# A change to a kernel

A Trainium2 kernel in Tile. Each change is traced through the code before it is run; then its result is given, and at the end why.

## The inputs

From the reference program:

~~~python
D_MODEL = 1024
BATCH = 1
SEQ = 256
DEPTH = 1
D_MIX = D_MODEL
C_CONV = D_MIX // 4
C_POOL = D_MIX // 4
C_ATTN = D_MIX - C_CONV - C_POOL
DIFF_HEADS = 4
DIFF_HEAD_DIM = C_ATTN // (2 * DIFF_HEADS)
CONV_WIDTH = 31
POOL_WINDOWS = (2, 4, 8, 16)
POOL_GROUP = C_POOL // len(POOL_WINDOWS)
N_IN = 2 * C_CONV + C_POOL + 3 * C_ATTN
N_EXPERT_GROUPS = 4
EXPERTS_PER_GROUP = 4
N_EXPERTS = N_EXPERT_GROUPS * EXPERTS_PER_GROUP
D_EXPERT = D_MODEL // 4
MOE_TOP_K = 2
ATTN_BLOCK = 128
NORM_EPS = 1e-6
DEPTH_2 = 2
HEAD_DIM = 64
A_Q_HEADS = 8
A_KV_HEADS = 2
WINDOW = 128
B_HEADS = 8
WIN_ROWS = 8
WIN_COLS = 16
QCOLS = 16
KCOLS = QCOLS + WIN_COLS
C_Q_HEADS = 8
C_KV_HEADS = 2
A_Q = A_Q_HEADS * HEAD_DIM
A_KV = A_KV_HEADS * HEAD_DIM
B_W = B_HEADS * HEAD_DIM
C_Q = C_Q_HEADS * HEAD_DIM
C_KV = C_KV_HEADS * HEAD_DIM
BRANCH_WIDTH = A_Q
N_BRANCH = 3
IN_SIZES = (A_Q, A_KV, A_KV, B_W, B_W, B_W, C_Q, C_KV, C_KV, N_BRANCH * D_MODEL)
D_FF = 2816
META = 16
BLOCK = 128
def setup_inputs(seed=0):
    out = dict(first_inputs(seed))
    for name, value in second_inputs(seed + 1).items():
        if name != "x":
            out[name + "_2"] = value
    return out
def setup_inputs(seed=0):
    import zlib
    import numpy as np
    out = dict(_drawn_inputs(seed))
    spreads = {}
    factors = {'conv_b': 3.695,
     'conv_ln_g': 4.726,
     'conv_ln_b': 7.047,
     'conv_pw_b': 3.74,
     'pool_scale': 3.844,
     'q_norm_g': 4.844,
     'k_norm_g': 4.341,
     'router_g_b': 8.0,
     'router_e_b': 8.0,
     'ffn1_norm_2': 6.122,
     'mix_norm_2': 8.0,
     'sink_a_2': 8.0,
     'rpb_b_2': 6.469,
     'qnorm_c_2': 8.0,
     'knorm_c_2': 8.0,
     'ffn2_norm_2': 6.295,
     'final_norm_2': 2.726}
    for name, (base, spread) in spreads.items():
        noise = np.random.default_rng([zlib.crc32(name.encode()), seed]).standard_normal(out[name].shape)
        drawn = base * np.exp(spread * noise) if base else spread * noise
        out[name] = __import__('jax').numpy.asarray(drawn.astype(out[name].dtype))
    for name, factor in factors.items():
        out[name] = (out[name] * factor).astype(out[name].dtype)
    return out
~~~

## The kernel

This version passes the check below. Parts that the changes do not touch are left out, as marked.

~~~python
from contextlib import ExitStack
import numpy as np
import concourse.bass as bass
from concourse import mybir
F32 = mybir.dt.float32
F32R = mybir.dt.float32r
I32 = mybir.dt.int32
AF = mybir.ActivationFunctionType
ALU = mybir.AluOpType
AX = mybir.AxisListType
PSUM = bass.MemoryType.PSUM
D = 1024
KC = 8
S = 256
META = 16
T = S + META
# ... lines 17 to 22 left out
HD = 64
RSQRT_MAGIC = float(0x5F3759DF)
LAM_INIT = 0.8 - 0.6 * float(np.exp(0.0))
# ... lines 26 to 28 left out
def order(ms, kc, first):
    out = [(k, m) for k in range(kc) for m in ms[:first]]
    for m in ms[first:]:
        out += [(k, m) for k in range(kc)]
    return out
FFN_IN_MS = [m for c in range(FC) for m in (c, FC + c)]
Z_MS = (
    [("ka", 0), ("qa", 0), ("va", 0), ("qa", 1), ("qa", 2), ("qa", 3)]
    + [(n, i) for i in range(4) for n in ("kb", "qb", "vb")]
    + [("g", m) for m in range(4)]
    + [("kc", 0), ("qc", 0), ("qc", 1), ("qc", 2), ("qc", 3), ("vc", 0)]
    + [("g", m) for m in range(4, 24)]
# ... lines 41 to 46 stand in the diff
        out += [("in", e)] if e < 16 else []
        out += [("down", e - 1)] if e else []
    return out
def z_columns():
    pair = lambda o, i: np.concatenate([np.arange(o + 64 * h, o + 64 * h + 64) for h in (i, i + 4)])
    run = lambda o, i: np.arange(o + 128 * i, o + 128 * i + 128)
    qa, ka, va, qb, kb, vb, qc, kc, vc, g = np.cumsum([0, 512, 128, 128, 512, 512, 512, 512, 128, 128])
    out = []
    for n, i in Z_MS:
        if n in ("qa", "qc"):
            out.append(pair(qa if n == "qa" else qc, i))
        else:
# ... lines 59 to 65 stand in the diff
    return out
def section_starts():
    out, t = {}, 0
    for n, c in sections():
# ... lines 70 to 73 left out
def cut(w, plan, rows=None, cols=None):
    kc, nm = w.shape[0] // 128, w.shape[1] // 128
    t = w.reshape(kc, 128, nm, 128).transpose(0, 2, 1, 3)
    return t[[k for k, m in plan], [m for k, m in plan]]
def lay_stream(i):
    st = section_starts()
    n_units = -(-st["end"] // UNIT)
    out = np.zeros((n_units, 128, UNIT, 128), np.float32)
    def put(name, tiles):
        t0, o = st[name], 0
        while o < len(tiles):
            u, s = divmod(t0 + o, UNIT)
            n = min(UNIT - s, len(tiles) - o)
            out[u, :, s:s + n] = tiles[o:o + n].transpose(1, 0, 2)
            o += n
    w1 = i["w_in"][0]
    plan = order(range(14), KC, 4)
    put("w1a", cut(w1, [(k, W1_COL[m]) for k, m in plan]))
    put("w1v", cut(w1, [(k, m) for k in range(KC) for m in range(14, 18)]))
    put("pw", cut(i["conv_pw_w"][0], order(range(2), 2, 0)))
    pool = np.zeros((2, 128, 128), np.float32)
    for g in range(4):
# ... lines 96 to 102 stand in the diff
            w = np.concatenate([i["w_gate"][0, e], i["w_up"][0, e]], 1)
            parts.append(cut(w, [(k, m) for k in range(KC) for m in range(4)]))
        else:
            parts.append(cut(i["w_down"][0, e], [(f, m) for f in range(2) for m in range(8)]))
    put("moe", np.concatenate(parts))
    cols = np.concatenate(z_columns())
    hp = np.concatenate([np.arange(64 * h, 64 * h + 64) for c in range(4) for h in (c, c + 4)])
    for l in range(2):
        for f in (1, 2):
            put(f"f{f}i{l}", cut(i[f"ffn{f}_w_in_2"][l], order(FFN_IN_MS, KC, 4)))
            put(f"f{f}o{l}", cut(i[f"ffn{f}_w_out_2"][l], order(range(8), FC, 0)))
        put(f"z{l}", cut(i["w_in_2"][l][:, cols], order(range(len(Z_MS)), KC, 4)))
# ... lines 115 to 125 left out
def lay_params(i):
    parts, at = [], 0
    def add(name, a):
        nonlocal at
        PARAMS[name] = (at, a.shape[1])
        parts.append(a)
        at += a.shape[1]
# ... lines 133 to 149 left out
    lam = np.zeros((128, 4), np.float32)
# ... lines 151 to 166 left out
def shared_tables():
    out = {}
    def add(name, a):
        out[name] = np.asarray(a)
# ... lines 171 to 204 left out
    half = np.zeros((128, 2))
# ... lines 206 to 212 left out
    sel = np.zeros((10, 5, 128))
# ... lines 214 to 218 left out
def block1_tables():
# ... lines 220 to 222 left out
        for qc in range(2):
# ... lines 224 to 229 left out
    sel = np.zeros((16, 8, 128))
    for c in range(8):
        for r in range(2):
            sel[2 * c + r, c, 64 * r:64 * r + 64] = 1
    out["sel"] = sel.reshape(16, 1024)
    return out
def moe_tables():
    return {
        "down": np.broadcast_to(np.arange(N_GROUPS, 0, -1)[None], (128, N_GROUPS)),
# ... lines 239 to 245 stand in the diff
    for _name, _a in _set.items():
        TABLES[_name] = (_at, _a.shape[1])
        _at += _a.shape[1]
def lay_tables(which):
    out = np.zeros((128, sum(a.shape[1] for a in TABLE_SETS[which].values())), np.float32)
    for name, a in TABLE_SETS[which].items():
        o, n = TABLES[name]
        out[:a.shape[0], o:o + n] = a
    return out
class Stream:
    def __init__(self, nc, src, first, last, wraw, wh, wl, depth, ahead):
        self.nc, self.src, self.depth, self.ahead = nc, src, depth, ahead
        self.wraw, self.wh, self.wl = wraw, wh, wl
# ... lines 259 to 261 left out
        self.raw, self.parts = {}, {}
    def load_to(self, n):
        while self.loaded < n and self.loaded * UNIT < self.last:
            t = self.wraw.tile([128, UNIT * 128], F32, name="raw")
            self.nc.sync.dma_start(t, self.src[self.loaded])
            self.raw[self.loaded] = t
            self.loaded += 1
# ... lines 269 to 296 left out
class Weave:
    def __init__(self):
        self.now, self.due = 0, []
    def after(self, ticks, fn):
        self.due.append((self.now + ticks, fn))
# ... lines 302 to 309 left out
    def run(self, fill, events, first, last):
        done = 0
        for _ in fill:
            self.tick()
            if self.now >= first:
                want = len(events) * (self.now + 1 - first) / (last - first)
                while done < min(len(events), int(want)) and events[done]():
                    done += 1
        while done < len(events) or self.due:
            if done < len(events) and events[done]():
                done += 1
            self.tick()
class Kernel:
    def __init__(self, ctx, tc, a):
# ... lines 324 to 326 left out
        self.const = pool("const", 1)
        self.act = pool("act", 1)
        self.tmp = pool("tmp", 2)
        self.tiny = pool("tiny", 4)
        self.mm = pool("mm", 4, space=PSUM)
        self.ps = pool("ps", 1, space=PSUM)
        self.starts = section_starts()
        self.stream = Stream(self.nc, a["stream"], 0, self.starts["end"], pool("wraw", 4), pool("wh", 9), pool("wl", 8), 4, 6)
# ... lines 335 to 347 stand in the diff
            nc.vector.tensor_scalar(self.nsink[:, 9 * l + 8:9 * l + 9], self.param(f"sinkm{l}"), -1.0, None, op0=ALU.mult)
    def weight(self, t):
        h, l = self.stream.chunk(t // CHUNK)
        s = slice(t % CHUNK * 128, t % CHUNK * 128 + 128)
        return h[:, s], l[:, s]
    def weight4(self, t):
        return self.stream.chunk(t // CHUNK)
    def mm_w(self, out, xh, xl, wh, wl, start, stop):
        mm = self.nc.tensor.matmul
        mm(out, xl, wh, start=start, stop=False)
        mm(out, xh, wh, start=False, stop=False)
        mm(out, xh, wl, start=False, stop=stop)
    def mm3(self, out, t, xh, xl, start, stop):
        h, l = self.weight(t)
        mm = self.nc.tensor.matmul
        mm(out, h, xl, start=start, stop=False)
        mm(out, h, xh, start=False, stop=False)
        mm(out, l, xh, start=False, stop=stop)
    def linear(self, name, plan, kc, xh, xl, n, evac, at=0, every=0):
        t = self.starts[name] + at
        acc, seen = {}, {}
        for i, (k, m) in enumerate(plan):
            w = n(m) if callable(n) else n
            if m not in acc:
                acc[m] = self.mm.tile([128, T], F32, name="acc")[:, :w]
                seen[m] = 0
            self.mm3(acc[m], t, xh(k)[:, :w], xl(k)[:, :w], seen[m] == 0, seen[m] == kc - 1)
            t += 1
            seen[m] += 1
            if seen[m] == kc:
                evac(m, acc.pop(m))
                if not every:
                    yield m
            if every and (i + 1) % every == 0:
# ... lines 382 to 388 stand in the diff
    def rsqrt(self, src, shape, mul, name):
        v = self.nc.vector
        a = self.tiny.tile(shape, F32, name=name + "a", tag="rs_a")
        y = self.tiny.tile(shape, F32, name=name + "y", tag="rs_y")
        h = self.tiny.tile(shape, F32, name=name + "h", tag="rs_h")
        t = self.tiny.tile(shape, F32, name=name + "t", tag="rs_t")
        v.tensor_scalar(a, src, mul, EPS, op0=ALU.mult, op1=ALU.add)
        v.tensor_scalar(y.bitcast(I32), a.bitcast(I32), -0.5, RSQRT_MAGIC, op0=ALU.mult, op1=ALU.add)
        v.tensor_scalar(h, a, -0.5, None, op0=ALU.mult)
        for _ in range(3):
            v.tensor_mul(t, y, y)
            v.tensor_mul(t, t, h)
            v.scalar_tensor_tensor(y, t, 1.5, y, op0=ALU.add, op1=ALU.mult)
        return y
    def norm_chunk(self, k, n, gain):
# ... lines 404 to 406 left out
        xh, xl = self.cur
# ... lines 408 to 412 left out
    def square_chunk(self, k, n):
        nc = self.nc
        x = self.X[:, k, :n]
        if k == 0:
            self.sq = self.tmp.tile([128, T], F32, name="sqacc", bufs=1)[:, :n]
# ... lines 418 to 427 left out
            nc.tensor.matmul(p[:, j:j + 1], self.sq[:, c:c + 128], self.table("ones")[:, :1], start=True, stop=True)
        w = len(cuts)
        return self.rsqrt(p[:, :w], [128, w], 1.0 / D, "nr")
    def spread(self, y, n):
        nc = self.nc
        dg = self.tmp.tile([128, T], F32, name="dg", tag="sq1")
        ident = self.table("ident")
        for j in range(2):
            nc.vector.tensor_scalar(dg[:, 128 * j:128 * j + 128], ident, y[:, j:j + 1], None, op0=ALU.mult)
        if n > S:
            nc.vector.tensor_scalar(dg[:, S:T], ident[:, 112:128], y[:, 2:3], None, op0=ALU.mult)
        b = self.ps.tile([128, 512], F32, name="pb", tag="t", bufs=2)[:, :n]
        nc.tensor.matmul(b, self.table("ones"), dg[:, :n], start=True, stop=True)
        return b
    def norm_rows(self, n):
        self.rtok = self.norm_tok(n)
# ... lines 444 to 446 left out
    def new_parts(self):
        self.cur = tuple(self.act.tile([128, KC, T], F32R, name=n) for n in ("xh", "xl"))
    def ffn(self, f, l, n, gain, n_next):
        nc = self.nc
        xh, xl = self.cur
# ... lines 452 to 455 left out
        def evac(m, p):
# ... lines 457 to 459 left out
                g = self.tmp.tile([128, T], F32, name="t2")[:, :n]
# ... lines 461 to 470 left out
        for _ in self.linear(f"f{f}i{l}", order(FFN_IN_MS, KC, 4), KC, lambda k: xh[:, k, :n], lambda k: xl[:, k, :n], n, evac):
# ... lines 472 to 479 left out
        for _ in self.linear(f"f{f}o{l}", order(range(8), FC, 0), FC, lambda k: ah[:, k, :n], lambda k: al[:, k, :n], n, evac2):
            pass
    def block2(self, first=False):
        nc = self.nc
        with ExitStack() as ctx:
# ... lines 485 to 492 left out
            for l in range(2):
                n = T if l == 0 else S
                self.ffn(1, l, T, f"mix_norm{l}", T)
                Mixer(self, l, n, *self.cur).run(lambda k: self.norm_chunk(k, n, f"ffn2_norm{l}"))
                self.ffn(2, l, n, "ffn1_norm1" if l == 0 else None, n)
            rb = self.norm_rows(S)
            out = self.act.tile([128, KC, S], F32, name="out", tag="xh")
            for k in range(KC):
                nc.vector.scalar_tensor_tensor(out[:, k], self.X[:, k, :S], self.param("final_norm", k), rb,
# ... lines 502 to 504 left out
class Block1:
    def __init__(self, K):
        self.K, self.nc = K, K.nc
    def run(self):
# ... lines 509 to 519 stand in the diff
        return self.p1.tile(shape, dt, name=name)
# ... lines 521 to 541 stand in the diff
        nc.tensor.matmul(p[:, :2], K.table("ones"), self.prod, start=True, stop=True)
        e = self.one([128, 2], "lam_e")
        nc.scalar.activation(e, p[:, :2], AF.Exp)
        self.nlam = self.one([128, 1], "nlam")
        nc.vector.scalar_tensor_tensor(self.nlam, e[:, 1:2], -LAM_INIT, e[:, 0:1], op0=ALU.add, op1=ALU.subtract)
# ... lines 547 to 555 stand in the diff
        self.cv = [self.one([128, S], f"cv{c}") for c in range(2)]
# ... lines 557 to 572 stand in the diff
            h, l = K.weight4(t + 4 * k)
# ... lines 574 to 584 stand in the diff
        kind, i = W1_KIND[m]
        if kind == "a":
            self.av[i] = z = K.tmp.tile([128, T], F32, name="t3")[:, :S]
            nc.vector.scalar_tensor_tensor(z, p, 0.5, rb, op0=ALU.mult, op1=ALU.mult)
        elif kind == "ag":
# ... lines 590 to 596 stand in the diff
            nc.vector.tensor_mul(z[:, 16:], p, rb)
            self.pool_mix(i, z)
# ... lines 599 to 628 stand in the diff
        d = K.tmp.tile([128, T], F32, name="t4")[:, :S]
        cur, w = z, 1
        sums = []
        while w < (4 if c == 0 else 16):
            nxt = self.p2.tile([128, 16 + S], F32, name=f"win{w}", bufs=1)
            g.memset(nxt[:, :16], 0.0)
            g.tensor_add(nxt[:, 16:], cur[:, 16:], cur[:, 16 - w:16 + S - w])
            cur, w = nxt, 2 * w
            sums.append(nxt)
        inv = self.table("count")[:, S * c:S * c + S]
# ... lines 639 to 643 left out
    def two(self, key, x):
        K, nc = self.K, self.nc
        h = self.one([128, S], f"{key[0]}{key[1]}h", F32R)
        l = self.one([128, S], f"{key[0]}{key[1]}l", F32R)
        nc.scalar.activation(h, x, AF.Copy)
        nc.vector.tensor_sub(l, x, h.bitcast(F32))
        self.qk[key] = h, l
    def conv_steps(self):
        K, nc = self.K, self.nc
        for j in range(31):
            for c in range(2):
                y, u = self.cv[c], self.u[c][:, j:j + S]
                w = K.param("conv_w", 31 * c + j)
                if j == 0:
                    nc.vector.tensor_scalar(y, u, w, K.param("conv_b", c), op0=ALU.mult, op1=ALU.add)
                else:
                    nc.vector.scalar_tensor_tensor(y, u, w, y, op0=ALU.mult, op1=ALU.add)
# ... lines 661 to 688 stand in the diff
        nc.scalar.activation(h, p, AF.Identity, scale=scale, bias=bias)
        if isinstance(bias, float):
# ... lines 691 to 749 stand in the diff
        mx = K.tiny.tile([128, 2], F32, name="m")
        sm = K.tiny.tile([128, 2], F32, name="s")
        for m in range(2):
            nc.vector.tensor_tensor_reduce(out=P[:, m, :w], in0=sc[:, m, :w], in1=self.table(f"alibi{h}{qc}"), scale=-1.0,
# ... lines 754 to 759 stand in the diff
        nc.vector.tensor_scalar(P[:, 0, :w], P[:, 0, :w], r[:, 0:1], None, op0=ALU.mult)
        nc.vector.scalar_tensor_tensor(P[:, 0, :w], P[:, 1, :w], r[:, 1:2], P[:, 0, :w], op0=ALU.mult, op1=ALU.add)
        self.st[qc, h] = P
    def turn(self, qc, h):
        K, nc = self.K, self.nc
        P = self.st[qc, h]
        p = K.ps.tile([128, 512], F32, name="pt", tag="t", bufs=2)
        w = 128 * (qc + 1)
        for c in range(qc + 1):
            nc.tensor.transpose(p[:, 128 * c:128 * c + 128], P[:, 0, 128 * c:128 * c + 128], K.table("ident"))
        t = self.p2.tile([128, S], F32, name="PT1")
        nc.scalar.activation(t[:, :w], p[:, :w], AF.Copy)
        self.st[qc, h] = t
    def pv(self, qc, h):
        K, nc = self.K, self.nc
        t = self.st[qc, h]
        p = K.ps.tile([128, 512], F32, name="po", tag="t", bufs=2)
        for c in range(qc + 1):
            nc.tensor.matmul(p[:, :128], t[:, 128 * c:128 * c + 128], self.v[:, c, 128 * h:128 * h + 128], start=c == 0, stop=c == qc)
        if h == 0:
            self.osb = self.p2.tile([128, 4, 128], F32, name="osb")
            self.oss = self.p2.tile([128, 4], F32, name="oss")
        nc.vector.tensor_copy(self.osb[:, h], p[:, :128])
        j = K.tmp.tile([128, T], F32, name="t2")
        nc.scalar.activation(j[:, :128], p[:, :128], AF.Square, accum_out=self.oss[:, h:h + 1])
# ... lines 785 to 794 stand in the diff
        if k == 0:
            self.xg = self.pm.tile([128, KC, S], F32, name="xg")
        nc.vector.tensor_scalar(self.xg[:, k], K.X[:, k, :S], K.param("ffn_norm_g", k), None, op0=ALU.mult)
        K.square_chunk(k, S)
    def moe(self):
        K, nc = self.K, self.nc
        ident = K.table("ident")
        r = K.norm_tok(S)
        self.hh = self.one([128, 2, D], "hh", F32R)
        self.hlo = self.one([128, 2, D], "hlo", F32R)
        lg = K.ps.tile([128, 512], F32, name="lg", tag="t", bufs=2)
        for j in range(2):
            for k in range(KC):
                nc.tensor.matmul(lg[:, 20 * j:20 * j + 20], self.xg[:, k, 128 * j:128 * j + 128], self.rw[:, k], start=k == 0, stop=k == KC - 1)
# ... lines 809 to 813 left out
                p = K.mm.tile([128, 512], F32, name="acc")
# ... lines 815 to 821 left out
        self.experts(after=lambda k: K.norm_chunk(k, T, "ffn1_norm0"))
    def first_max(self, x, w, name):
        K, nc = self.K, self.nc
# ... lines 825 to 840 left out
    def route(self, logits):
        K, nc = self.K, self.nc
# ... lines 843 to 858 left out
        tmp = t("tmp", [128, 2, 4])
# ... lines 860 to 879 left out
        o2, p2 = self.first_max(rest, 4, "e2")
# ... lines 881 to 889 left out
        v.tensor_tensor(o2, o2, bc(p2, 4), op=ALU.mult)
        v.tensor_add(self.gates, self.gates, o2)
        p = K.ps.tile([128, 512], F32, name="rk", tag="t", bufs=2)
        nc.tensor.matmul(p[:, 0:4], self.table("before"), self.oh[:, 0], start=True, stop=True)
        nc.tensor.matmul(p[:, 4:8], self.table("before"), self.oh[:, 1], start=True, stop=False)
        nc.tensor.matmul(p[:, 4:8], K.table("ones"), self.oh[:, 0], start=False, stop=True)
        for j in range(2):
            nc.tensor.matmul(p[:, 8:12], K.table("ones"), self.oh[:, j], start=j == 0, stop=j == 1)
# ... lines 898 to 905 left out
        K, nc = self.K, self.nc
# ... lines 907 to 918 left out
                p = K.mm.tile([128, 512], F32, name="acc")
# ... lines 920 to 928 left out
        p = K.ps.tile([128, 512], F32, name="pt", tag="t", bufs=2)
        for j in range(2):
            nc.tensor.transpose(p[:, 128 * j:128 * j + 128], ohf[:, j], K.table("ident"))
# ... lines 932 to 938 left out
    def gate_up(self, e, src, t):
        K, nc = self.K, self.nc
        (xh, xl), _, gw = src
        acc = K.mm.tile([128, 512], F32, name="acc")
# ... lines 943 to 950 left out
        K, nc = self.K, self.nc
        p = K.ps.tile([128, 512], F32, name="pt", tag="t", bufs=2)
        for f in range(2):
            nc.tensor.transpose(p[:, 128 * f:128 * f + 128], s[:, 128 * f:128 * f + 128], K.table("ident"))
# ... lines 955 to 960 left out
        K = self.K
# ... lines 962 to 968 left out
        K, nc = self.K, self.nc
# ... lines 970 to 986 left out
    def experts(self, base=0, after=lambda k: None):
        K = self.K
# ... lines 989 to 992 left out
        for e in range(17):
# ... lines 994 to 996 left out
            if pend is not None:
                pe, at, psrc = pend
                if pe % 4 == 0:
                    acc = K.ps.tile([128, 2, 512], F32, name="sc")
# ... lines 1001 to 1018 left out
        K, nc = self.K, self.nc
# ... lines 1020 to 1028 left out
class Mixer:
    def __init__(self, K, l, n, xh, xl):
        self.K, self.nc, self.l, self.n, self.xh, self.xl = K, K.nc, l, n, xh, xl
        self.final = set()
        self.z, self.bias, self.mp, self.mpm = {}, {}, {}, {}
    def run(self, after):
        K, nc, l, n = self.K, self.nc, self.l, self.n
        self.gates = K.big.tile([128, 24, T], F32, name="gates", tag="bigA")
        ob = K.big.tile([128, 24, T], F32R, name="ob", tag="bigB")
        self.oh, self.ol = ob[:, :12], ob[:, 12:]
        self.rb = K.norm_rows(T)
        self.ssq = None
        self.weave = Weave()
        self.after = self.weave.after
        first = 14 if n == T else 10
        self.weave.run(self.fillers(), self.events(), first, 2 * len(Z_MS) + 8)
        self.finish(after)
    def fillers(self):
        K = self.K
        width = lambda m: self.n if Z_MS[m][0] in ("qa", "qb", "qc", "g") else T
        yield from K.linear(f"z{self.l}", order(range(len(Z_MS)), KC, 4), KC, lambda k: self.xh[:, k], lambda k: self.xl[:, k],
                            width, self.evac, every=4)
        for b in range(2):
            yield from self.up(b)
    def evac(self, m, p):
        K, nc = self.K, self.nc
        kind, i = Z_MS[m]
# ... lines 1056 to 1062 left out
        if kind in ("qb", "kb"):
            z = K.kvb.tile([128, T], F32, name="z" + kind)
        elif kind in ("va", "vb", "vc"):
# ... lines 1066 to 1069 left out
        if kind in ("qa", "qb"):
# ... lines 1071 to 1074 left out
        if kind in ("qa", "ka"):
# ... lines 1076 to 1079 left out
        elif kind in ("vb", "va", "vc"):
            self.values(kind, i, z)
        elif kind in ("qb", "kb"):
            self.final.add((kind, i))
        else:
            s = K.tmp.tile([128, T], F32, name="t2")[:, :w]
# ... lines 1086 to 1088 left out
        K, nc = self.K, self.nc
# ... lines 1090 to 1103 left out
    def values(self, kind, i, z):
        K, nc = self.K, self.nc
# ... lines 1106 to 1110 left out
        ident = K.table("ident")
# ... lines 1112 to 1116 left out
            p = K.ps.tile([128, 512], F32, name="pv", tag="t", bufs=2)
# ... lines 1118 to 1120 left out
        def meta():
            p = K.ps.tile([128, 512], F32, name="pw", tag="t", bufs=2)
# ... lines 1123 to 1126 left out
    def head_squares(self, kind, i, s):
        K, nc = self.K, self.nc
        w = s.shape[1]
        if self.ssq is None:
            self.ssq = K.tiny.tile([128, 3, 10], F32, name="ssq")
# ... lines 1132 to 1134 left out
        p = K.ps.tile([128, 512], F32, name="ph", tag="t", bufs=2)
        cuts = [0, 128] if w == S else [0, 128, T - 128]
        for j, o in enumerate(cuts):
            nc.tensor.matmul(p[:, 2 * j:2 * j + 2], s[:, o:o + 128], K.table("half"), start=True, stop=True)
# ... lines 1139 to 1142 left out
    def norm_c(self):
        K, nc = self.K, self.nc
        y = K.rsqrt(self.ssq, [128, 3, 10], 1.0 / HD, "rc")
        yt = K.tmp.tile([10, T], F32, name="yt", bufs=1)
        def turn():
            p = K.ps.tile([128, 512], F32, name="pt", tag="t", bufs=2)
            for j in range(3):
                nc.tensor.transpose(p[:10, 128 * j:128 * j + 128], y[:, j], K.table("ident"))
            nc.scalar.activation(yt[:, :S], p[:10, :S], AF.Copy)
            nc.scalar.activation(yt[:, S:T], p[:10, S + 128 - META:S + 128], AF.Copy)
        def one(c):
            key = ("kc", 0) if c == 4 else ("qc", c)
            z = self.z[key]
            self.final.add(key)
            w = z.shape[1]
            self.rope(z, "C", "knorm" if c == 4 else "qnorm")
            b = K.ps.tile([128, 512], F32, name="pb", tag="t", bufs=2)[:, :w]
            nc.tensor.matmul(b, K.table("selC")[:10, 128 * c:128 * c + 128], yt[:, :w], start=True, stop=True)
            nc.vector.scalar_tensor_tensor(z, z, 1.0 if c == 4 else HD ** -0.5, b, op0=ALU.mult, op1=ALU.mult)
# ... lines 1162 to 1164 left out
    def events(self):
        self.pt = {}
        pairs = [(b, i) for b in range(3) for i in range(4)]
        out = []
        def step(f, *a):
            def event():
                if f == self.scores and not all(k in self.final for k in self.needs(*a)):
                    return False
                f(*a)
                return True
            out.append(event)
        order = []
# ... lines 1177 to 1199 left out
    def needs(self, b, i, qc):
        n = "abc"[b]
        ks = [("q" + n, j) for j in (range(4) if qc == 2 else [i])]
# ... lines 1203 to 1209 left out
    def softmax(self, sc, P, Pm, heads, keys=slice(0, T)):
        K, nc = self.K, self.nc
# ... lines 1212 to 1229 left out
        K, nc = self.K, self.nc
# ... lines 1231 to 1239 left out
        for h, _, _ in heads:
# ... lines 1241 to 1243 left out
    def scores(self, b, i, qc):
        K, nc, l = self.K, self.nc, self.l
        sc = K.ps.tile([128, 2, 512], F32, name="sc")
        P = K.soft.tile([128, 2, T], F32, name="P", bufs=3)
        Pm = K.soft.tile([128, 2, META], F32, name="Pm", bufs=4)
        nxt = self.next_unit.get((b, i, qc))
        if nxt and nxt[0] == 1 and nxt[2] < 2:
            self.bias[nxt] = K.soft.tile([128, 2, T], F32, name="bias")
            nc.sync.dma_start(self.bias[nxt], K.a["rpb"][l, nxt[1], nxt[2]])
        self.pt[b, i, qc] = P, Pm
        if qc == 2:
            qd = K.tmp.tile([128, 4, 32], F32, name="qd", bufs=1)
            nc.gpsimd.memset(qd, 0.0)
            for c in range(4):
                q, k, _ = self.qkv(b, c)
# ... lines 1259 to 1261 left out
            for c in range(4):
                q, k, _ = self.qkv(b, c)
# ... lines 1264 to 1269 left out
        q, k, _ = self.qkv(b, i)
# ... lines 1271 to 1282 left out
        K, nc = self.K, self.nc
        ident = K.table("ident")
        P, _ = self.pt[b, i, qc]
        p = K.ps.tile([128, 512], F32, name="pt", tag="t", bufs=2)
# ... lines 1287 to 1294 left out
            p = K.ps.tile([128, 512], F32, name="pt", tag="t", bufs=2)
# ... lines 1296 to 1301 left out
        big, small = self.turned
# ... lines 1303 to 1306 left out
        self.pt[b, i] = big, small
    def turn_meta(self, b, i):
        K, nc = self.K, self.nc
        big, small = self.pt[b, i]
        p = K.ps.tile([128, 512], F32, name="pt", tag="t", bufs=2)
        for c in range(2):
            nc.tensor.transpose(p[:32, 128 * c:128 * c + 128], self.pt[b, i, c][1].rearrange("p h k -> p (h k)"), K.table("ident"))
# ... lines 1314 to 1317 left out
    def pv(self, b, i):
        K, nc, n = self.K, self.nc, self.n
        big, small = self.pt[b, i]
        v, vm = self.qkv(b, i)[2]
        o = K.ps.tile([128, 512], F32, name="po", tag="t", bufs=2)[:, :n]
        nc.tensor.matmul(o, vm, small[:, :n], start=True, stop=False)
        for c in range(2):
            for h in range(2):
                nc.tensor.matmul(o[64 * h:64 * h + 64], v[:, c, 64 * h:64 * h + 64], big[:, c, h, :n], start=False, stop=c == 1)
        j = 4 * b + i
        nc.scalar.activation(self.oh[:, j, :n], o, AF.Copy)
        nc.vector.tensor_sub(self.ol[:, j, :n], o, self.oh[:, j, :n].bitcast(F32))
    def up(self, b):
        K, nc, n = self.K, self.nc, self.n
# ... lines 1332 to 1348 left out
    def finish(self, after):
        K, nc, n = self.K, self.nc, self.n
        for _ in self.up(2):
            pass
        def evac(m, p):
            x = K.X[:, m, :n]
            nc.vector.scalar_tensor_tensor(x, p, 0.5, x, op0=ALU.mult, op1=ALU.add)
            after(m)
        for _ in K.linear(f"wo{self.l}", order(range(8), KC, 4), KC, lambda k: self.oh[:, k, :n],
                          lambda k: self.ol[:, k, :n], n, evac):
            pass
# ... lines 1360 to 1373 left out
        K = Kernel(ctx, tc, a)
# ... lines 1375 to 1391 left out
~~~

## The check

Each version is built for the chip and then run in the instruction-level simulator with its race detector on. The run must end, and the outputs must be finite and agree with the reference within bounds. A version can fail by a data race, a semaphore race, a deadlock, NaN or inf, wrong values, a read of memory that it has not written, or a refusal by the build. The simulator fills memory that was never written with NaN and refuses most reads of bytes that still belong to an earlier tile. Tile gives a tile its slot at its first write; tiles of one tag take their slots in the order in which the code first writes them, while other ready work may be reordered; a deadlock over slots is found when the kernel is built.

## Change 1, to the kernel above

~~~diff
--- before.py
+++ after.py
@@ -41,6 +41,7 @@
 )
 W1_KIND = ([("a", 0), ("ag", 0), ("a", 1), ("ag", 1)] + [(n, i) for i in range(4) for n in "qk"] + [("p", 0), ("p", 1)])
 W1_COL = [{"a": 0, "ag": 2, "p": 4, "q": 6, "k": 10}[n] + i for n, i in W1_KIND]
+W1_OUT = (2, 3, 4, 5, 6, 7, 0, 1)
 def moe_order():
     out = []
     for e in range(17):
@@ -59,7 +60,7 @@
             out.append(run({"ka": ka, "va": va, "qb": qb, "kb": kb, "vb": vb, "kc": kc, "vc": vc, "g": g}[n], i))
     return out
 def sections():
-    out = [("w1a", 14 * KC), ("w1v", 4 * KC), ("pw", 4), ("pool", 2), ("pad", 2), ("w1o", 64), ("moe", 16 * 48)]
+    out = [("w1a", 14 * KC), ("w1v", 4 * KC), ("pool", 2), ("pad", 2), ("w1o0", 8), ("pw", 4), ("w1o1", 56), ("moe", 16 * 48)]
     for l in range(2):
         out += [(f"f1i{l}", 2 * FC * KC), (f"f1o{l}", FC * KC), (f"z{l}", len(Z_MS) * KC), (f"br{l}", 96),
                 (f"wo{l}", 64), (f"f2i{l}", 2 * FC * KC), (f"f2o{l}", FC * KC)]
@@ -96,7 +97,9 @@
         o = 64 * (g % 2)
         pool[g // 2, o:o + 64, o:o + 64] = i["pool_w"][0, g]
     put("pool", pool)
-    put("w1o", cut(i["w_out"][0], order(range(4), KC, 4) + order(range(4, 8), KC, 4)))
+    out1 = cut(i["w_out"][0], [(k, 4 * g + m) for g in range(2) for k in W1_OUT for m in range(4)])
+    put("w1o0", out1[:8])
+    put("w1o1", out1[8:])
     parts = []
     for kind, e in moe_order():
         if kind == "in":
@@ -239,7 +242,10 @@
         "before": np.arange(128)[:, None] < np.arange(128)[None],
         "iota": np.broadcast_to(np.arange(128)[None], (128, 128)),
     }
-TABLE_SETS = {"tables": shared_tables(), "tables1": block1_tables(), "tablesm": moe_tables()}
+_all = shared_tables()
+_core = ("ident", "ones", "half")
+TABLE_SETS = {"core": {n: _all[n] for n in _core}, "tables": {n: a for n, a in _all.items() if n not in _core},
+              "tables1": block1_tables(), "tablesm": moe_tables()}
 TABLES = {}
 for _set in TABLE_SETS.values():
     _at = 0
@@ -335,13 +341,15 @@
     def setup(self):
         nc, a = self.nc, self.a
         self.tab = self.const.tile([128, a["tables"].shape[1]], F32, name="tab")
+        self.core = self.const.tile([128, a["core"].shape[1]], F32, name="core")
         self.par = self.const.tile([128, a["params"].shape[1]], F32, name="par")
         self.X = self.const.tile([128, KC, T], F32, name="X")
         self.nsink = self.const.tile([128, 18], F32, name="nsink")
         nc.sync.dma_start(self.par, a["params"])
-        nc.sync.dma_start(self.X[:, :, :S], a["x"])
-        nc.sync.dma_start(self.X[:, :, S:], a["meta"])
-        nc.scalar.dma_start(self.tab, a["tables"])
+        for k in range(0, KC, 2):
+            nc.sync.dma_start(self.X[:, k:k + 2, :S], a["x"][:, k:k + 2])
+        self.stream.load_to(1)
+        nc.sync.dma_start(self.core, a["core"])
         self.stream.load_to(4)
         for l in range(2):
             nc.vector.tensor_scalar(self.nsink[:, 9 * l:9 * l + 8], self.param(f"sink{l}", 0, 8), -1.0, None, op0=ALU.mult)
@@ -382,7 +390,7 @@
                 yield m
     def table(self, name):
         o, n = TABLES[name]
-        return self.tab[:, o:o + n]
+        return (self.core if name in TABLE_SETS["core"] else self.tab)[:, o:o + n]
     def param(self, name, j=0, n=1):
         o, _ = PARAMS[name]
         return self.par[:, o + j:o + j + n]
@@ -509,11 +517,12 @@
         K = self.K
         with K.tc.tile_pool(name="mo", bufs=1) as self.pm:
             with K.tc.tile_pool(name="b1", bufs=1) as self.p1, K.tc.tile_pool(name="b1d", bufs=2) as self.p2:
-                self.small()
+                self.weave = Weave()
+                self.after = self.weave.after
                 for k in range(KC):
                     K.norm_chunk(k, S, "attn_norm_g")
-                self.project()
-                self.attend()
+                self.small()
+                self.mixers()
             with K.tc.tile_pool(name="m1", bufs=1) as self.p1, K.tc.tile_pool(name="m2", bufs=2) as self.p2:
                 self.moe()
     def one(self, shape, name, dt=F32):
@@ -521,21 +530,25 @@
     def small(self):
         K, nc, a = self.K, self.nc, self.K.a
         self.tab = self.one([128, a["tables1"].shape[1]], "tab1")
-        nc.scalar.dma_start(self.tab, a["tables1"])
         self.rw = self.pm.tile([128, KC, 20], F32, name="rw")
         self.rbias = self.pm.tile([128, 20], F32, name="rbias")
         self.tabm = self.pm.tile([128, a["tablesm"].shape[1]], F32, name="tabm")
-        nc.scalar.dma_start(self.tabm, a["tablesm"])
-        nc.scalar.dma_start(self.rw, a["router_w"])
-        nc.scalar.dma_start(self.rbias, a["router_b"])
         prod = self.one([128, 2], "prod")
         for j in range(2):
-            nc.vector.tensor_mul(prod[:, j:j + 1], K.param("lambda", 2 * j), K.param("lambda", 2 * j + 1))
+            nc.gpsimd.tensor_mul(prod[:, j:j + 1], K.param("lambda", 2 * j), K.param("lambda", 2 * j + 1))
         self.prod = prod
         self.qg = self.one([128, 1], "qg")
-        nc.vector.tensor_scalar(self.qg, K.param("q_norm_g"), HD ** -0.5, None, op0=ALU.mult)
+        nc.gpsimd.tensor_scalar(self.qg, K.param("q_norm_g"), HD ** -0.5, None, op0=ALU.mult)
         self.sg = self.one([128, 1], "sg")
-        nc.vector.tensor_scalar(self.sg, K.param("attn_sub_norm_g"), 1.0 - LAM_INIT, None, op0=ALU.mult)
+        nc.gpsimd.tensor_scalar(self.sg, K.param("attn_sub_norm_g"), 1.0 - LAM_INIT, None, op0=ALU.mult)
+    def more_tables(self):
+        K, nc, a = self.K, self.nc, self.K.a
+        nc.sync.dma_start(self.tab, a["tables1"])
+        nc.sync.dma_start(self.tabm, a["tablesm"])
+        nc.sync.dma_start(self.rw, a["router_w"])
+        nc.sync.dma_start(self.rbias, a["router_b"])
+        nc.sync.dma_start(K.X[:, :, S:], a["meta"])
+        nc.sync.dma_start(K.tab, a["tables"])
     def lam(self):
         K, nc = self.K, self.nc
         p = K.ps.tile([128, 512], F32, name="pl", tag="t", bufs=2)
@@ -547,9 +560,8 @@
     def table(self, name):
         o, n = TABLES[name]
         return (self.tabm if name in TABLE_SETS["tablesm"] else self.tab)[:, o:o + n]
-    def project(self):
-        K, nc = self.K, self.nc
-        xh, xl = K.cur
+    def mixers(self):
+        K, nc = self.K, self.nc
         self.rb = K.norm_rows(S)
         self.rtok = K.rtok
         self.u = [self.one([128, 30 + S], f"u{c}") for c in range(2)]
@@ -557,16 +569,22 @@
         for c in range(2):
             nc.gpsimd.memset(self.u[c][:, :30], 0.0)
         self.mix = self.p1.tile([128, 2, KC, S], F32R, name="mix")
-        self.qk = {}
-        self.av = {}
+        self.qk, self.av, self.st = {}, {}, {}
+        self.final = set()
         self.ssq = self.one([128, 2, 16], "ssq1")
+        self.after(4, self.more_tables)
+        self.after(6, self.lam)
+        self.weave.run(self.fillers(), self.events(), 24, 48)
+        self.finish()
+    def fillers(self):
+        K = self.K
+        xh, xl = K.cur
+        plan = order(range(len(W1_KIND)), KC, 4)
         conv = self.conv_steps()
-        self.lam()
-        plan = order(range(len(W1_KIND)), KC, 4)
-        for m in K.linear("w1a", plan, KC, lambda k: xh[:, k, :S], lambda k: xl[:, k, :S], S, self.evac):
-            if m >= 3:
-                for _ in range(7):
-                    next(conv, None)
+        for i, _ in enumerate(K.linear("w1a", plan, KC, lambda k: xh[:, k], lambda k: xl[:, k], S, self.evac, every=4)):
+            yield
+            for _ in range(2 if i >= 8 else 0):
+                next(conv, None)
         acc = [K.mm.tile([128, 512], F32, name="acc") for _ in range(2)]
         t = K.starts["w1v"]
         for k in range(KC):
@@ -574,11 +592,46 @@
             for j in range(2):
                 s = slice(128 * j, 128 * j + 128)
                 K.mm_w(acc[j], xh[:, k, s], xl[:, k, s], h, l, k == 0, k == KC - 1)
+            yield
+            for _ in range(3):
+                next(conv, None)
         self.v = self.one([128, 2, 512], "v")
         for j in range(2):
-            nc.scalar.activation(self.v[:, j], acc[j], AF.Copy, scale=self.rtok[:, j:j + 1])
+            self.nc.scalar.activation(self.v[:, j], acc[j], AF.Copy, scale=self.rtok[:, j:j + 1])
+        self.final.add("v")
         for _ in conv:
             pass
+        self.after(3, lambda: None)
+        self.conv_norm()
+        for c in range(2):
+            h, l = self.qk["pool", c]
+            evac = lambda m, p: self.mixed(2 + c, p, scale=K.param("pool_scale", c))
+            yield from K.linear("pool", [(0, 0)], 1, lambda k: h, lambda k: l, S, evac, at=c)
+        yield from self.out_tiles(0, (2, 3))
+        while ("conv", 1) not in self.qk:
+            yield
+        yield
+        evac = lambda m, p: self.mixed(m, p, bias=K.param("conv_pw_b", m))
+        yield from K.linear("pw", order(range(2), 2, 0), 2, lambda k: self.qk["conv", k][0], lambda k: self.qk["conv", k][1], S, evac)
+    def out_tiles(self, g, ks):
+        K = self.K
+        if ks[0] == W1_OUT[0]:
+            self.acc = [K.mm.tile([128, T], F32, name="acc")[:, :S] for _ in range(4)]
+        for k in ks:
+            j = 32 * g + 4 * W1_OUT.index(k)
+            t = K.starts["w1o0"] + j if j < 8 else K.starts["w1o1"] + j - 8
+            for m in range(4):
+                K.mm3(self.acc[m], t + m, self.mix[:, 0, k], self.mix[:, 1, k], k == W1_OUT[0], k == W1_OUT[-1])
+            yield k
+    def finish(self):
+        K, nc = self.K, self.nc
+        for g in range(2):
+            for _ in self.out_tiles(g, W1_OUT[2:] if g == 0 else W1_OUT):
+                pass
+            for m in range(4):
+                x = K.X[:, 4 * g + m, :S]
+                nc.vector.tensor_add(x, x, self.acc[m])
+                self.moe_chunk(4 * g + m)
     def evac(self, m, p):
         K, nc = self.K, self.nc
         rb = self.rb
@@ -590,7 +643,8 @@
             z = K.tmp.tile([128, T], F32, name="t1")[:, :S]
             nc.vector.tensor_mul(z, p, rb)
             nc.scalar.activation(z, z, AF.Tanh, scale=0.5)
-            nc.vector.scalar_tensor_tensor(self.u[i][:, 30:], z, 1.0, self.av.pop(i), op0=ALU.add, op1=ALU.mult)
+            a = self.av.pop(i)
+            self.after(1, lambda: nc.vector.scalar_tensor_tensor(self.u[i][:, 30:], z, 1.0, a, op0=ALU.add, op1=ALU.mult))
         elif kind == "p":
             z = self.p2.tile([128, 16 + S], F32, name="pin")
             nc.gpsimd.memset(z[:, :16], 0.0)
@@ -599,30 +653,39 @@
         else:
             z = self.one([128, S], f"z{kind}{i}")
             nc.vector.tensor_mul(z, p, rb)
-            c = 2 * i + (kind == "k")
+            self.qk[kind, i] = z
             s = K.tmp.tile([128, T], F32, name="t2")[:, :S]
             nc.scalar.activation(s, z, AF.Square)
-            q = K.ps.tile([128, 512], F32, name="ph", tag="t", bufs=2)
+            self.after(2, lambda: self.head_squares(kind, i, s))
+    def head_squares(self, kind, i, s):
+        K, nc = self.K, self.nc
+        c = 2 * i + (kind == "k")
+        q = K.ps.tile([128, 512], F32, name="ph", tag="t", bufs=2)
+        for j in range(2):
+            nc.tensor.matmul(q[:, 2 * j:2 * j + 2], s[:, 128 * j:128 * j + 128], K.table("half"), start=True, stop=True)
+        nc.vector.tensor_copy(self.ssq[:, :, 2 * c:2 * c + 2], q[:, :4].rearrange("p (j r) -> p j r", r=2))
+        if (kind, i) == ("k", 3):
+            self.norm_qk()
+    def norm_qk(self):
+        K, nc = self.K, self.nc
+        y = K.rsqrt(self.ssq, [128, 2, 16], 1.0 / HD, "rq")
+        yt = self.one([16, S], "yt1")
+        def turn():
+            p = K.ps.tile([128, 512], F32, name="pt", tag="t", bufs=2)
             for j in range(2):
-                nc.tensor.matmul(q[:, 2 * j:2 * j + 2], s[:, 128 * j:128 * j + 128], K.table("half"), start=True, stop=True)
-            nc.vector.tensor_copy(self.ssq[:, :, 2 * c:2 * c + 2], q[:, :4].rearrange("p (j r) -> p j r", r=2))
-            self.qk[kind, i] = z
-            if (kind, i) == ("k", 3):
-                self.norm_qk()
-    def norm_qk(self):
-        K, nc = self.K, self.nc
-        y = K.rsqrt(self.ssq, [128, 2, 16], 1.0 / HD, "rq")
-        p = K.ps.tile([128, 512], F32, name="pt", tag="t", bufs=2)
-        for j in range(2):
-            nc.tensor.transpose(p[:16, 128 * j:128 * j + 128], y[:, j], K.table("ident"))
-        yt = self.one([16, S], "yt1")
-        nc.scalar.activation(yt, p[:16, :S], AF.Copy)
-        for c in range(8):
-            i, kind = c // 2, "qk"[c % 2]
-            z = self.qk[kind, i]
-            b = K.ps.tile([128, 512], F32, name="pb", tag="t", bufs=2)[:, :S]
-            nc.tensor.matmul(b, self.table("sel")[:16, 128 * c:128 * c + 128], yt, start=True, stop=True)
-            nc.vector.scalar_tensor_tensor(z, z, self.qg if kind == "q" else K.param("k_norm_g"), b, op0=ALU.mult, op1=ALU.mult)
+                nc.tensor.transpose(p[:16, 128 * j:128 * j + 128], y[:, j], K.table("ident"))
+            nc.scalar.activation(yt, p[:16, :S], AF.Copy)
+        def one(i):
+            for kind in "qk":
+                c = 2 * i + (kind == "k")
+                z = self.qk[kind, i]
+                b = K.ps.tile([128, 512], F32, name="pb", tag="t", bufs=2)[:, :S]
+                nc.tensor.matmul(b, self.table("sel")[:16, 128 * c:128 * c + 128], yt, start=True, stop=True)
+                nc.vector.scalar_tensor_tensor(z, z, self.qg if kind == "q" else K.param("k_norm_g"), b, op0=ALU.mult, op1=ALU.mult)
+            self.final.add(i)
+        self.after(2, turn)
+        for i in range(4):
+            self.after(4 + i, lambda i=i: one(i))
     def pool_mix(self, c, z):
         K, nc = self.K, self.nc
         g = nc.gpsimd
@@ -661,28 +724,32 @@
                 yield
     def conv_norm(self):
         K, nc = self.K, self.nc
-        p = K.ps.tile([128, 512], F32, name="pm", tag="t", bufs=2)[:, :S]
-        for c in range(2):
-            nc.tensor.matmul(p, K.table("ones"), self.cv[c], start=c == 0, stop=c == 1)
-        yield
         sq = []
-        for c in range(2):
-            nc.vector.scalar_tensor_tensor(self.cv[c], p, -1.0 / 256, self.cv[c], op0=ALU.mult, op1=ALU.add)
-            s = K.tmp.tile([128, T], F32, name="t2")[:, :S]
-            nc.scalar.activation(s, self.cv[c], AF.Square)
-            sq.append(s)
-        p = K.ps.tile([128, 512], F32, name="pq", tag="t", bufs=2)
-        for j in range(2):
+        def mean():
+            p = K.ps.tile([128, 512], F32, name="pm", tag="t", bufs=2)[:, :S]
             for c in range(2):
-                nc.tensor.matmul(p[:, j:j + 1], sq[c][:, 128 * j:128 * j + 128], K.table("ones")[:, :1], start=c == 0, stop=c == 1)
-        y = K.rsqrt(p[:, :2], [128, 2], 1.0 / 256, "rl")
-        yield
-        b = K.spread(y, S)
-        for c in range(2):
-            nc.vector.scalar_tensor_tensor(self.cv[c], self.cv[c], K.param("conv_ln_g", c), b, op0=ALU.mult, op1=ALU.mult)
-            nc.scalar.activation(self.cv[c], self.cv[c], AF.Silu, bias=K.param("conv_ln_b", c))
-            self.two(("conv", c), self.cv[c])
-        yield
+                nc.tensor.matmul(p, K.table("ones"), self.cv[c], start=c == 0, stop=c == 1)
+            for c in range(2):
+                nc.vector.scalar_tensor_tensor(self.cv[c], p, -1.0 / 256, self.cv[c], op0=ALU.mult, op1=ALU.add)
+                s = K.tmp.tile([128, T], F32, name="t2")[:, :S]
+                nc.scalar.activation(s, self.cv[c], AF.Square)
+                sq.append(s)
+        def var():
+            p = K.ps.tile([128, 512], F32, name="pq", tag="t", bufs=2)
+            for j in range(2):
+                for c in range(2):
+                    nc.tensor.matmul(p[:, j:j + 1], sq[c][:, 128 * j:128 * j + 128], K.table("ones")[:, :1], start=c == 0, stop=c == 1)
+            y = K.rsqrt(p[:, :2], [128, 2], 1.0 / 256, "rl")
+            self.after(2, lambda: scale(y))
+        def scale(y):
+            b = K.spread(y, S)
+            for c in range(2):
+                nc.vector.scalar_tensor_tensor(self.cv[c], self.cv[c], K.param("conv_ln_g", c), b, op0=ALU.mult, op1=ALU.mult)
+                nc.scalar.activation(self.cv[c], self.cv[c], AF.Silu, bias=K.param("conv_ln_b", c))
+            for c in range(2):
+                self.two(("conv", c), self.cv[c])
+        self.after(1, mean)
+        self.after(2, var)
     def mixed(self, m, p, cols=slice(0, S), scale=1.0, bias=0.0):
         K, nc = self.K, self.nc
         h, l = self.mix[:, 0, m, cols], self.mix[:, 1, m, cols]
@@ -691,59 +758,30 @@
             nc.vector.scalar_tensor_tensor(l, p, scale, h.bitcast(F32), op0=ALU.mult, op1=ALU.subtract)
         else:
             nc.vector.scalar_tensor_tensor(l, p, bias, h.bitcast(F32), op0=ALU.add, op1=ALU.subtract)
-    def pointwise(self):
-        K = self.K
-        evac = lambda m, p: self.mixed(m, p, bias=K.param("conv_pw_b", m))
-        yield from K.linear("pw", order(range(2), 2, 0), 2, lambda k: self.qk["conv", k][0], lambda k: self.qk["conv", k][1], S, evac)
-        for c in range(2):
-            h, l = self.qk["pool", c]
-            evac = lambda m, p: self.mixed(2 + c, p, scale=K.param("pool_scale", c))
-            yield from K.linear("pool", [(0, 0)], 1, lambda k: h, lambda k: l, S, evac, at=c)
-    def attend(self):
+    def events(self):
         units = [(qc, h) for qc in range(2) for h in range(4)]
-        fill = self.fillers()
-        self.st = {}
-        n = len(units)
-        for s in range(n + 2):
-            if s < n:
-                self.scores(*units[s])
-            if 0 <= s - 1 < n:
-                self.turn(*units[s - 1])
-            if 0 <= s - 2 < n:
-                self.pv(*units[s - 2])
-            next(fill, None)
-        for _ in fill:
-            pass
-        self.finish()
-    def fillers(self):
-        yield from self.conv_norm()
-        yield from self.pointwise()
-        yield from self.out_tiles(0, 0, 4)
-    def out_tiles(self, g, k0, k1):
-        K = self.K
-        if k0 == 0:
-            self.acc = [K.mm.tile([128, T], F32, name="acc")[:, :S] for _ in range(4)]
-        t = K.starts["w1o"] + 32 * g + 4 * k0
-        for k in range(k0, k1):
-            for m in range(4):
-                K.mm3(self.acc[m], t, self.mix[:, 0, k], self.mix[:, 1, k], k == 0, k == KC - 1)
-                t += 1
-            yield k
-    def finish(self):
-        K, nc = self.K, self.nc
-        for g in range(2):
-            for _ in self.out_tiles(g, 4 if g == 0 else 0, KC):
-                pass
-            for m in range(4):
-                x = K.X[:, 4 * g + m, :S]
-                nc.vector.tensor_add(x, x, self.acc[m])
-                self.moe_chunk(4 * g + m)
+        out = []
+        def step(f, *a):
+            def event():
+                if f == self.scores and a[1] not in self.final or f == self.pv and "v" not in self.final:
+                    return False
+                f(*a)
+                return True
+            out.append(event)
+        for s in range(len(units) + 3):
+            if s < len(units):
+                step(self.scores, *units[s])
+            if 0 <= s - 2 < len(units):
+                step(self.turn, *units[s - 2])
+            if 0 <= s - 3 < len(units):
+                step(self.pv, *units[s - 3])
+        return out
     def scores(self, qc, h):
         K, nc = self.K, self.nc
         w = 128 * (qc + 1)
         q, k = self.qk["q", h], self.qk["k", h]
         sc = K.ps.tile([128, 2, 512], F32, name="sc")
-        P = self.p2.tile([128, 2, S], F32, name="P1")
+        P = self.p2.tile([128, 2, S], F32, name="P1", bufs=3)
         for m in range(2):
             p = slice(64 * m, 64 * m + 64)
             nc.tensor.matmul(sc[:, m, :w], q[p, 128 * qc:128 * qc + 128], k[p, :w], start=True, stop=True)
@@ -754,6 +792,9 @@
                                            scalar=BIG, op0=ALU.add, op1=ALU.min, accum_out=mx[:, m:m + 1])
         for m in range(2):
             nc.scalar.activation(P[:, m, :w], P[:, m, :w], AF.Exp, scale=-1.0, bias=mx[:, m:m + 1], accum_out=sm[:, m:m + 1])
+        self.after(1, lambda: self.combine(qc, h, P, sm, w))
+    def combine(self, qc, h, P, sm, w):
+        K, nc = self.K, self.nc
         r = K.tiny.tile([128, 2], F32, name="r")
         nc.vector.reciprocal(r, sm)
         nc.vector.tensor_mul(r[:, 1:2], r[:, 1:2], self.nlam)
@@ -785,10 +826,15 @@
         if h < 3:
             return
         y = K.rsqrt(self.oss, [128, 4], 1.0 / 128, "ro")
+        osb = self.osb
+        for h in range(4):
+            nc.vector.tensor_scalar(osb[:, h], osb[:, h], y[:, h:h + 1], None, op0=ALU.mult)
+        self.after(2, lambda: self.turn_back(qc, osb))
+    def turn_back(self, qc, osb):
+        K, nc = self.K, self.nc
         p = K.ps.tile([128, 512], F32, name="pt", tag="t", bufs=2)
         for h in range(4):
-            nc.vector.tensor_scalar(self.osb[:, h], self.osb[:, h], y[:, h:h + 1], None, op0=ALU.mult)
-            nc.tensor.transpose(p[:, 128 * h:128 * h + 128], self.osb[:, h], K.table("ident"))
+            nc.tensor.transpose(p[:, 128 * h:128 * h + 128], osb[:, h], K.table("ident"))
         self.mixed(slice(4, 8), p.rearrange("p (h q) -> p h q", h=4), cols=slice(128 * qc, 128 * qc + 128), scale=self.sg)
     def moe_chunk(self, k):
         K, nc = self.K, self.nc
~~~

### Trace

1. The diff, hunk by hunk.
- `W1_OUT = (2, 3, 4, 5, 6, 7, 0, 1)`: contraction order of the block-1 output product.
- `sections`: `pw` moves behind `pool`, `pad` and a new `w1o0` (8 tiles); `w1o1` holds 56.
- `lay_stream`: `out1` cut by `W1_OUT`, put as `w1o0` and `w1o1`.
- `TABLE_SETS`: new set `core` (ident, ones, half) and the rest of `tables`.
- `setup`: SBUF tile `core`, `X` loaded in four parts; meta and `tab` loads move away.
- `table`: chooses `core` or `tab`.
- `Block1.run`, `small`, `more_tables`, `lam`: a `Weave`, small products on gpsimd, table loads deferred to tick 4.
- `mixers`, `fillers`, `out_tiles`, `finish`: new issue order, PSUM tag `acc` of pool `mm`.
- `evac`, `head_squares`, `norm_qk`, `conv_norm`: work deferred by ticks; tags `t1`, `t2`, `t3`, PSUM tag `t`.
- `mixed` onwards: `pointwise` and `attend` go, `events` comes; `P1` gets `bufs=3`; `combine` and `turn_back` are deferred.

2. Stream layout. Are the indices consistent? `w1a` is 14*8 = 112 tiles, `w1v` 32, so `pool` is at 144, `pad` 146, `w1o0` 148, `pw` 156, `w1o1` 160, `moe` 216. The old total was 4+2+2+64 = 72; the new is 2+2+8+4+56 = 72, so `moe` does not move. `out1` has 2*8*4 = 64 tiles, for `g`, then `k` in `W1_OUT`, then `m`. `j = 32 * g + 4 * W1_OUT.index(k)`: g=0, k=2 gives 0; k=3 gives 4; k=4 gives 8, hence `w1o1`+0; k=1 gives 28; g=1, k=2 gives 32, hence `w1o1`+24; the last is 60+3-8 = 55. Consumption is `w1a`, `w1v`, `pool`, `w1o0`, `pw`, `w1o1`, rising as laid out. Closed by the `t = K.starts["w1o0"] + j if j < 8 else ...` line.

3. Tables. Who writes the bytes under the new names? `core` is loaded in `setup` before the norm reads `ones` and `ident`. The entry `a["core"]` is produced in lines left out. `self.tab`, `tabm`, `rw`, `rbias` and `K.tab` are written in `more_tables` at tick 4. The first evacuations come at the end of the first 32 tiles, which is the eighth yield with `every=4`; `count`, `sel` and `alibi` readers all follow those. In the printed block-1 code `K.table` is asked only for ident, ones and half, all in `core`. Meta columns of `X` are read in the `norm_chunk(k, T, ...)` passed to `experts`, after tick 4. Nothing found.

4. The moved small products. `nc.gpsimd.tensor_mul(prod...)` and the two `tensor_scalar` lines read `par` and write SBUF tiles. The Trainium skill's PSUM page bars GPSIMD from PSUM only; no PSUM operand is here. `lam` at tick 6 reads `prod`, written in `small`. Closed by the SBUF `one(...)` tiles.

5. Deferred work in tags of two slots. `s` of `t2` is written at evacuation and read by `head_squares` two ticks later; columns after the first four take eight tiles, two ticks each, so at most two live. `t3` holds `av[0]` and `av[1]`, `t1` two gates, each read one tick later. Two slots serve each.

6. Weave and events. Could `turn` meet a missing `self.st`? `combine` runs one tick after `scores`. `len(events)` is 24 and the window is 24 to 48, so `want` = now − 23 (assuming one count per tick from 0, `tick` itself being left out). The list begins sc0, sc1, sc2, t0, sc3, t1, p0, sc4, t2, p1, sc5, t3, p2, sc6, t4. The event p0 waits for `"v"`: 28 yields for `w1a` and 8 for `w1v` precede, and the thirty-seventh resume adds it before the first pool yield. At now = 37 `want` is 14, so the run ends with sc6, index 13; t4, index 14, is left for the next tick, when the callback has set `st[1, 0]`. Narrow, but it closes. At that moment P of units 4, 5 and 6 are live, which fits `bufs=3`, unit 3 having been turned first.

7. Does the filler loop `while ("conv", 1) not in self.qk: yield` end? `mean` is due at +1, `var` at +2, `scale` two ticks after that, and `scale` calls `two(("conv", c), ...)` for both c. `run` ticks after every yield, so the key appears. It ends.

8. PSUM slots of pool `mm`. `self.mm = pool("mm", 4, space=PSUM)` gives four slots for the tag of tiles named `acc`. The rest of PSUM is `ps`: two slots of tag `t` (2 KiB each) and one two-bank `sc`, four banks. With four for `mm` that is all eight banks, so `mm` has no spare.

9. The tiles named `acc` in the new order. In `fillers`:
- `w1v` writes two tiles, read by the two `activation(self.v...)` lines, then free.
- Each `K.linear("pool", ...)` writes one and evacuates it through `mixed`, then free.
- `yield from self.out_tiles(0, (2, 3))`: `ks[0] == W1_OUT[0]` is 2 == 2, so `self.acc = [K.mm.tile(...) for _ in range(4)]` takes four tiles. k=2 has `start` true, k=3 neither flag; `stop` is `k == W1_OUT[-1]`, that is k=1. All four groups remain open.
- Then `yield from K.linear("pw", order(range(2), 2, 0), ...)`, whose first trip does `acc[m] = self.mm.tile([128, T], F32, name="acc")`: a fifth tile.

10. Is a slot released before that fifth first write? The last accesses of the four are in `finish`: `out_tiles(0, W1_OUT[2:])` is k = 4, 5, 6, 7, 0, 1, then `nc.vector.tensor_add(x, x, self.acc[m])`. `ks[0]` is 4 there, so the same `self.acc` is used. A slot is free only once all accessors of its tile are done, so all four stay held until k=1 has been multiplied and added.

11. Can `finish` go ahead of `pw`? Matmuls with k=0 and k=1 read `self.mix[:, 0, 0]` and `self.mix[:, 0, 1]` and their low parts. These are written only by `mixed(m, p, bias=K.param("conv_pw_b", m))` for m = 0, 1, from the `pw` accumulators; `pool` writes 2 and 3, `turn_back` writes slice(4, 8). So the chain is: `pw` m=0 matmul needs an `acc` slot; the slot needs the `tensor_add` of `self.acc`; that needs matmul k=0; that needs `mix` 0; that needs the `pw` m=0 matmul. It is a closed cycle that reordering cannot break, since every edge is a data or slot dependency.

12. Did the earlier order have this? There `yield from self.pointwise()` completed `pw` and `pool` before `out_tiles(0, 0, 4)` opened the four tiles. From then until `finish`, attention took only `ps` tiles. Moving `out_tiles` ahead of `pw` created the overlap. Could the tiles fall under different tags? Both are named `acc` in `K.mm`, and another tag of four would need banks that step 8 shows are not there.

13. Remaining places, briefly. `turn_back` binds `osb` and `qc` as arguments, and its `h` loop is local. The pool lambdas `evac` capture `c`, but each generator is drained before `c` changes, and `h, l` likewise. `mixed` for the pool passes `scale` with float bias, as its branch expects. No earlier fault appears.

14. Forecast. The tables and the event timing close. The `acc` shortage holds on every schedule and is met when slots are assigned: four open accumulators wait for `mix` 0 and 1, while `pw`, which makes them, waits for a fifth slot. The expected result is a deadlock over slots found at the build.

Verdict before the run: it deadlocks (chance of passing: 3 in 100).

### Result

The version deadlocked.

~~~text
DeadlockException: Deadlock detected!
Tile raw_1249 (needed by I-1250, InstDMACopy from kernel.py::272) is waiting for a slot of tag 'raw' (without tag= or offset=, a tile's tag is its name) of pool 'wraw' (bufs=4); all of that tag's slots are held by raw_1022, raw_1080, raw_1108, raw_948.
Tile po_1160 (needed by I-1161, InstMatmult from kernel.py::819) is waiting for a slot of tag 't' of pool 'ps' (bufs=2); all of that tag's slots are held by po_1139, pt_1156.
Tile t2_1144 (needed by I-1145, InstActivation from kernel.py::825) is waiting for a slot of tag 't2' (without tag= or offset=, a tile's tag is its name) of pool 'tmp' (bufs=2); all of that tag's slots are held by t2_1134, t2_1137.
If the tiles on a line above must be live at the same time, raise bufs= for their tag or give some of them another tag.
  line 1433, in kernel: with tile.TileContext(nc) as tc:
~~~

## Trying a fix

Two `tmp` tiles named `t2` are held and a third is wanted. `t2_1134` and `t2_1137` are likely the squares that `mean` writes and only `var` reads, one tick later. The events kept back by `"v"` run between them. In that backlog the first `pv` writes `po_1139`, and its `Square` waits for `t2_1144`; `turn` takes `pt_1156`; the next `pv` waits with `po_1160`. `var` needs tag `t` behind `po_1160`, so the squares stay held. `raw_1249` likely only follows. The change's deferral of `mean` and `var` set this off. The squares need slots that attention never takes: `t3` has two, idle once `u` is written, at no extra space. Separately, steps 9 to 11 hold: `pw` needs a fifth `acc`. Tag `t` can hold it and keeps the new order.

~~~diff
--- before.py
+++ after.py
@@ -612,6 +612,11 @@
             yield
         yield
-        evac = lambda m, p: self.mixed(m, p, bias=K.param("conv_pw_b", m))
-        yield from K.linear("pw", order(range(2), 2, 0), 2, lambda k: self.qk["conv", k][0], lambda k: self.qk["conv", k][1], S, evac)
+        for m in range(2):
+            p = K.ps.tile([128, 512], F32, name="pp", tag="t", bufs=2)[:, :S]
+            for k in range(2):
+                h, l = self.qk["conv", k]
+                K.mm3(p, K.starts["pw"] + 2 * m + k, h, l, k == 0, k == 1)
+            self.mixed(m, p, bias=K.param("conv_pw_b", m))
+            yield m
     def out_tiles(self, g, ks):
         K = self.K
@@ -732,5 +737,5 @@
             for c in range(2):
                 nc.vector.scalar_tensor_tensor(self.cv[c], p, -1.0 / 256, self.cv[c], op0=ALU.mult, op1=ALU.add)
-                s = K.tmp.tile([128, T], F32, name="t2")[:, :S]
+                s = K.tmp.tile([128, T], F32, name="t3")[:, :S]
                 nc.scalar.activation(s, self.cv[c], AF.Square)
                 sq.append(s)
~~~

With the squares in `t3`, the `Square` results of `pv` pass through `t2` freely, tag `t` drains, and `var` runs. The four open `acc` tiles no longer meet a fifth, because each `pw` result sits in a `t` slot that `mixed` empties at once. Tile order `2 * m + k` and the number of yields are unchanged, and no new tag takes space. The remaining risk is another hold behind these two, in the left-out stream or table code. Chance of passing: 80 in 100.

The patched version passed the check.

The pass confirms that the two hunks together clear the cycle over `t2` and `t` and leave no other fault that the check sees; the patched version was not run on a chip. The numbers of the message bear out whose tiles they are: `t2_1134` and `t2_1137` come just before `po_1139`, as the two squares of `mean` come before the first `pv` of the backlog. The message does not show why `pt_1156` is still held. The cycle does not need it: once `pt_1156` left its slot, `po_1160` would take it, and its own `Square` would wait behind `t2_1144`. That `raw_1249` only follows rests on lines of `Stream` that are left out, and on the pass. Neither hunk was run alone, so the need for the `pw` hunk rests on the code. The patch cures the fault and keeps the change's issue order. It gives up some slack: `pw` now shares the two slots of tag `t` with attention. A tile of its own in `p2` for the squares is another place to mend; the space it needs was not counted.

## Why change 1 failed

The rule that decides the case is in the check's text: tiles of one tag are first written in code order. So a tile whose use would free others cannot pass an earlier tile of its tag that is itself waiting.

In the kernel before the change, `conv_norm` had no yield between the `Square` instructions and the matmuls into `pq`, so no `pv` could come between.

For `acc` the rule is that a slot is free only after the last use of its tile. There `pointwise` ran before `out_tiles` opened its four.

On a chip. The build stops while the instructions are being ordered, so no program exists and nothing reaches a chip.

The trace in hindsight. The outcome was reached by another cause than the reported one: steps 9 to 11 decided it with the `acc` shortage, which no line of the message names. That cycle does follow from the code, but it was not run alone; the patched version lacks it, because `pw` writes into tag `t`.

Step 5, "Two slots serve each": false for `t2`. The two `sq` tiles and the first `pv`'s `j` already make three between `mean` and `var`.

Step 13, "No earlier fault appears": false; the `t2` cycle comes earlier in program order.

Step 6 had the catch-up of events but did not join it to `mean`; it rested partly on the unprinted `tick`.

To carry over. When a straight block is split into delayed callbacks, list every user of each tag it holds across the gap, including the events that can catch up there, and check whether its releasing instruction needs a slot queued behind one of those users.
